# A change to a kernel

A Trainium2 kernel in Tile. Each change is traced through the code before it is run; then its result is given, and at the end why.

## The inputs

From the reference program:

~~~python
D_MODEL = 2048
BATCH = 1
SEQ = 128
DEPTH = 1
DEC_BATCH = 1
DEC_SEQ = 256
PAST_LEN = 128
GRID_W = 64
D_MIX = D_MODEL
D_HY = D_MIX // 2
HY_ORDER = 2
HY_SHORT = 3
HY_BANDS = 16
HY_EMB_DIM = 1 + 2 * HY_BANDS
HY_FILTER_HIDDEN = 64
HY_SIN_FREQ = 1.0
HY_WINDOW_SHIFT = 0.05
HY_DECAY_MIN = 3.07
HY_DECAY_MAX = 15.35
D_GDN = D_MIX - D_HY
GDN_HEADS = 8
GDN_DK = D_GDN // GDN_HEADS
GDN_DV = D_GDN // GDN_HEADS
GDN_SHORT = 3
GDN_CHUNK = 64
W_IN_COLS = 3 * D_HY + 4 * D_GDN + 4 * GDN_HEADS
D_FF = 5632
N_MOD = 9
RMS_EPS = 1e-6
POS_BASE = 10000.0
kernel_name = 'hyena_gdn_macaron_prefix_flow_step'
~~~

The reference program's inputs, by name, type and shape:

~~~text
x_prompt: float32 [1, 128, 2048]
x_sample: float32 [1, 256, 2048]
state_gdn: float32 [1, 1, 2, 8, 128, 128]
c: float32 [1, 2048]
c_ctx: float32 [2048]
ada_w: float32 [1, 2048, 18432]
ada_b: float32 [1, 18432]
norm_pre: float32 [1, 3, 2048]
norm_post: float32 [1, 3, 2048]
ffn_wg: float32 [1, 2, 2048, 5632]
ffn_wu: float32 [1, 2, 2048, 5632]
ffn_wd: float32 [1, 2, 5632, 2048]
w_in: float32 [1, 2048, 7200]
w_out: float32 [1, 2048, 2048]
hy_conv_w: float32 [1, 3, 3072]
hy_f_w1: float32 [1, 33, 64]
hy_f_b1: float32 [1, 64]
hy_f_w2: float32 [1, 64, 64]
hy_f_b2: float32 [1, 64]
hy_f_w3: float32 [1, 64, 4096]
hy_decay: float32 [1, 2, 1024]
hy_bias: float32 [1, 2, 1024]
hy_out_norm: float32 [1, 1024]
gdn_conv_w: float32 [1, 3, 3072]
gdn_a_log: float32 [1, 2, 8]
gdn_dt_bias: float32 [1, 2, 8]
gdn_o_norm: float32 [1, 128]
~~~

## The kernel

This version passes the check below. Parts that the changes do not touch are left out, as marked.

~~~python
import math
from contextlib import ExitStack
import numpy as np
import concourse.bass as bass
import concourse.tile as tile
from concourse import mybir
F32 = mybir.dt.float32
F32R = mybir.dt.float32r
BF16 = mybir.dt.bfloat16
AF = mybir.ActivationFunctionType
ALU = mybir.AluOpType
PSUM = bass.MemoryType.PSUM
DRAM = bass.MemoryType.DRAM
P = 128
D = 2048
KT = D // P
NP_ = 128
NS = 256
T = NP_ + NS
FF = 5632
NBLK = FF // 512
NMOD = 9
DH = 1024
HEADS = 8
EPS = 1e-6
GRID_W = 64
BANDS = 16
HID = 64
PE_ROWS = (0, 2, 3, 5, 7, 8, 10, 12, 13, 15)
LEVELS = (2, 4, 8, 16, 32, 64)
SEG = ((0, NP_), (NP_, T))
_IN = ["x_prompt", "x_sample", "state_gdn", "c", "c_ctx", "ada_w", "ada_b", "norm_pre", "norm_post",
# ... lines 33 to 35 left out
_OUT = [(1, NP_, D), (1, NS, D), (1, 1, 2, HEADS, 128, 128)]
def constants():
    f4 = np.float32
# ... lines 39 to 42 left out
    col = np.tile(np.arange(GRID_W, dtype=f4), rows)
# ... lines 44 to 51 left out
    ident = np.eye(P)
# ... lines 53 to 58 left out
    lv = np.zeros((P, len(LEVELS), 2, P))
    for a, s in enumerate(LEVELS):
        blk, half = i // (2 * s), (i // s) % 2
        for d in range(2):
            lv[:, a, d, :] = (blk[:, None] == blk[None, :]) & (half[:, None] == 1 - d) & (half[None, :] == d)
    one = np.zeros((P, 2, P))
    one[:, 0, :] = -1.0 * ((i[:, None] % 2 == 0) & (i[None, :] == i[:, None] + 1))
    one[:, 1, :] = -1.0 * ((i[:, None] % 2 == 1) & (i[None, :] == i[:, None] - 1))
    c["tri"] = np.concatenate([tri_f, tri_b, strict_f, strict_b], axis=1).astype(f4)
    c["lv"] = np.concatenate([one.reshape(P, -1), lv.reshape(P, -1)], axis=1).astype(f4)
    def dft(n):
        t = np.arange(n)
        f = np.arange(n)
        ang = 2.0 * math.pi * ((t[:, None] * f[None, :]) % (2 * n)) / (2 * n)
        alt = (-1.0) ** t
        im = -np.sin(ang)
        im[:, 0] = alt
        fwd = np.concatenate([np.cos(ang), im], axis=1)
        gr = np.cos(ang.T) / n
        gr[0] *= 0.5
        gi = -np.sin(ang.T) / n
        gi[0] = alt / (2 * n)
        return fwd, np.concatenate([gr, gi], axis=0)
# ... lines 82 to 86 left out
    feats, tt = [], []
# ... lines 88 to 97 left out
class Builder:
    def __init__(self, ctx, tc, ins, outs, dbg=None):
        self.ctx, self.tc, self.nc = ctx, tc, tc.nc
        self.I, self.O = ins, outs
        self.dbg = dbg or {}
        self.side, self.rate, self.credit = None, 0.0, 0.0
    def pool(self, stack, name, bufs=1, **kw):
        return stack.enter_context(self.tc.tile_pool(name=name, bufs=bufs, **kw))
    def dump(self, name, ap):
        if name in self.dbg:
            self.nc.sync.dma_start(out=self.dbg[name], in_=ap)
    def aux(self, name="aux"):
        return self.psa.tile([P, 512], F32, tag="aux", name=name)
    def acc(self):
        return self.psm.tile([P, T], F32, tag="mm", name="mm")
    def split(self, hi, lo, src):
        self.nc.scalar.copy(out=hi, in_=src)
        self.nc.vector.tensor_tensor(out=lo, in0=src, in1=hi, op=ALU.subtract)
    def unit(self, src, cols=256):
# ... lines 117 to 122 left out
        raw = self.wp.tile([P, 4, 256], F32, tag="raw", name="raw", bufs=3)
        self.nc.sync.dma_start(out=raw[:, :nk, :cols], in_=src.rearrange("(k p) n -> p k n", p=P))
        hi = self.wp.tile([P, 4, 256], F32R, tag="hi", name="hi", bufs=3)
        lo = self.wp.tile([P, 4, 256], F32R, tag="lo", name="lo", bufs=3)
        self.split(hi[:, :nk, :cols], lo[:, :nk, :cols], raw[:, :nk, :cols])
        return hi, lo
    def mm3(self, out, w, k, c, xh, xl, first, last):
        hi, lo = w
        t = self.nc.tensor
        t.matmul(out, hi[:, k, c], xh, start=first, stop=False)
        t.matmul(out, hi[:, k, c], xl, start=False, stop=False)
        t.matmul(out, lo[:, k, c], xh, start=False, stop=last)
    def proj(self, mats, xh, xl, order=(0, 1, 2, 3)):
        mats = [(m + (256,))[:3] for m in mats]
        res = [[self.acc() for _ in range(max(1, m[2] // P))] for m in mats]
        for a, kg in enumerate(order):
            us = [self.unit(w[kg * 512:kg * 512 + 512, c0:c0 + n], n) for w, c0, n in mats]
            for k in range(4):
                kk = kg * 4 + k
                for pts, u, m in zip(res, us, mats):
                    for n, pt in enumerate(pts):
                        wd = min(P, m[2])
                        self.mm3(pt[:wd], u, k, slice(n * P, n * P + wd), xh[:, kk], xl[:, kk],
                                 a == 0 and k == 0, a == len(order) - 1 and k == 3)
        return res
    def setup(self):
        nc, I = self.nc, self.I
        cst = self.cst
        base = cst.tile([P, 256], F32, name="base")
        nc.sync.dma_start(out=base, in_=I["base"])
        self.ident, self.ones = base[:, 0:P], base[:, P:2 * P]
        small = cst.tile([P, 4], F32, name="small")
# ... lines 155 to 158 left out
        self.sel = cst.tile([P, 4], F32, name="sel")
        self.pick = cst.tile([P, 2, 32], F32, name="pick")
# ... lines 161 to 166 left out
        mh = cst.tile([P, 16], F32, name="mh")
        nc.vector.memset(mh, -0.5)
        self.mhalf = mh
# ... lines 170 to 181 left out
        vec = cst.tile([P, tot], F32, name="vec")
        self.vec = {}
        o = 0
        with ExitStack() as st:
            rp = self.pool(st, "rows")
            rt = rp.tile([P, ng, P], F32, name="rt")
# ... lines 188 to 201 left out
        cs = cst.tile([P, KT, 32], F32, name="cs")
# ... lines 203 to 206 left out
        self.modT = cst.tile([P, NMOD, 2, KT], F32, name="modT")
        nc.vector.tensor_scalar(out=self.vec["gconv"], in0=self.vec["gconv"], scalar1=0.5, scalar2=None, op0=ALU.mult)
        nc.vector.tensor_scalar(out=self.vec["onorm"], in0=self.vec["onorm"], scalar1=0.5, scalar2=None, op0=ALU.mult)
    def load_x(self, x):
        nc, I = self.nc, self.I
        rows = NS // GRID_W
        with ExitStack() as st:
            pl = self.pool(st, "xl")
            po = pl.tile([P, 8 * (rows + GRID_W)], F32, tag="po", name="po")
# ... lines 216 to 218 left out
            for t in range(3):
                for hf in range(2):
                    c = slice(hf * DH, hf * DH + DH)
                    xt = pl.tile([P, DH], F32, tag="xt", name="xt", bufs=2)
# ... lines 223 to 239 left out
    def ada(self, m, pool, pe=(), acc=None):
# ... lines 241 to 244 left out
        if pe:
            pa = self.psm.tile([P, 512], F32, tag="mm", name="ada")
        if acc is not None:
            acc, extra = acc[:, :2], acc[:, 2]
        else:
            acc = pool.tile([P, 2, D], F32, tag="acc", name="acc", bufs=1)
        for kt in range(KT):
            for hf in range(2):
                if pe and (2 * kt + hf) % 6 < 2:
                    aw = extra[:, hf * DH:hf * DH + DH]
                else:
                    aw = pool.tile([P, DH], F32, tag="aw", name="aw", bufs=4 if pe else 2)
# ... lines 257 to 279 left out
        sb = pool.tile([P, 512], F32, tag="asb", name="asb", bufs=1)
        nc.scalar.copy(out=sb, in_=pa)
        pt = self.aux()
# ... lines 283 to 290 left out
    def drain_side(self):
        while self.side is not None:
            if next(self.side, self) is self:
                self.side = None
    def rms(self, pool, get, n, const, dim_tag):
        nc = self.nc
        ps = self.aux("sums")
        for i in range(n):
            sq = pool.tile([P, T], F32, tag="sq", name="sq", bufs=5)
# ... lines 300 to 302 left out
        sb = pool.tile([P, T], F32, tag="sq", name="ssb", bufs=5)
        nc.vector.tensor_copy(out=sb, in_=ps[:, :T])
        pt = self.aux("tok")
        for t in range(3):
            nc.tensor.matmul(pt[:, t:t + 1], sb[:, t * P:t * P + P], const, start=True, stop=True)
        r = pool.tile([P, 4], F32, tag="r4", name="r4", bufs=2)
# ... lines 309 to 311 left out
    def coef(self, pool, i):
        ab = pool.tile([P, 2, KT], F32, tag="ab", name="ab", bufs=2)
        g = self.vec["pre"][:, i * KT:i * KT + KT]
        for v in range(2):
            self.nc.vector.scalar_tensor_tensor(out=ab[:, v], in0=self.modT[:, 3 * i + 1, v], scalar=1.0, in1=g,
                                                op0=ALU.add, op1=ALU.mult)
        return ab
    def modulate(self, pool, i, k, ab, x, rb, hh, hl):
        nc = self.nc
        h = pool.tile([P, T], F32, tag="h", name="h", bufs=3)
        nc.vector.tensor_tensor(out=h, in0=x[:, k], in1=rb[:, :T], op=ALU.mult)
        for v, (a, b) in enumerate(SEG):
            nc.scalar.activation(out=h[:, a:b], in_=h[:, a:b], func=AF.Identity,
                                 bias=self.modT[:, 3 * i, v, k:k + 1], scale=ab[:, v, k:k + 1])
        self.split(hh[:, k], hl[:, k], h)
    def operands(self):
        return (self.big.tile([P, KT, T], F32R, tag="b24", name="hh"),
                self.big.tile([P, KT, T], F32R, tag="b24", name="hl"))
    def prenorm(self, pool, x, i):
        rb = self.rms(pool, lambda k: x[:, k], KT, self.c_d, "d")
        ab = self.coef(pool, i)
        hh, hl = self.operands()
        for k in range(KT):
            self.modulate(pool, i, k, ab, x, rb, hh, hl)
        return hh, hl
    def fold_start(self, pool, x, i, half, last=False):
        nc = self.nc
        pg = pool.tile([P, 2, KT], F32, tag="pg", name="pg", bufs=1)
# ... lines 340 to 344 left out
        if not last:
            for k in range(KT):
                sq = pool.tile([P, T], F32, tag="sq", name="sq", bufs=5)
                nc.scalar.activation(out=sq, in_=x[:, k], func=AF.Square)
                self.add_sum(3, k, sq)
    def add_sum(self, q, k, sq):
        self.nc.tensor.matmul(self.f["ps"][32 * q:32 * q + 32, :T], self.ones[:, :32], sq, start=k == 0, stop=k == KT - 1)
    def fold(self, k, y):
        nc, f = self.nc, self.f
        sq = f["pool"].tile([P, T], F32, tag="sq", name="sq", bufs=5)
# ... lines 355 to 360 left out
        xy = f["pool"].tile([P, T], F32, tag="sq", name="xy", bufs=5)
        nc.gpsimd.tensor_tensor(out=xy, in0=y, in1=f["x"][:, k], op=ALU.mult)
        sy = f["pool"].tile([P, T], F32, tag="sq", name="sy", bufs=5)
        nc.scalar.activation(out=sy, in_=y, func=AF.Square)
        return sums + [(1, k, xy), (2, k, sy)]
    def spread(self, r):
        rb = self.aux("rb")
        for t in range(3):
            self.nc.tensor.matmul(rb[:, t * P:t * P + P], r[:, t:t + 1].to_broadcast([P, P]), self.ident, start=True, stop=True)
        return rb
    def fold_end(self):
        nc, f = self.nc, self.f
        tt, ts, st = nc.vector.tensor_tensor, nc.vector.tensor_scalar, nc.vector.scalar_tensor_tensor
        n = 32 if f["last"] else P
        sb = f["pool"].tile([P, T], F32, tag="sq", name="ssb", bufs=5)
        nc.vector.tensor_copy(out=sb[:n], in_=f["ps"][:n, :T])
        pt = self.aux("tok")
# ... lines 378 to 380 left out
        r = f["pool"].tile([P, 3, 3], F32, tag="r3", name="r3", bufs=1)
        r1, r2, s = r[:, 0], r[:, 1], r[:, 2]
        ts(out=s, in0=m[:, :, 0], scalar1=EPS, scalar2=None, op0=ALU.add)
# ... lines 384 to 386 left out
        tt(out=s, in0=m[:, :, 2], in1=r1, op=ALU.mult)
        st(out=s, in0=m[:, :, 1], scalar=2.0, in1=s, op0=ALU.mult, op1=ALU.add)
        tt(out=s, in0=s, in1=r1, op=ALU.mult)
        st(out=s, in0=s, scalar=EPS, in1=m[:, :, 3], op0=ALU.add, op1=ALU.add)
        nc.gpsimd.tensor_tensor(out=r2, in0=s, in1=self.mhalf[:, :3], op=ALU.pow)
        return r1, r2
    def bridge(self, pool, x, y, i):
        nc = self.nc
        ab = self.coef(pool, i)
        r1, r2 = self.fold_end()
        b1, b2 = self.spread(r1), self.spread(r2)
        hh, hl = self.operands()
        for k in range(KT):
            w = pool.tile([P, T], F32, tag="h", name="w", bufs=3)
            nc.vector.tensor_tensor(out=w, in0=y[:, k], in1=b1[:, :T], op=ALU.mult)
            nc.gpsimd.tensor_tensor(out=x[:, k], in0=x[:, k], in1=w, op=ALU.add)
            self.modulate(pool, i, k, ab, x, b2, hh, hl)
        return hh, hl
    def ffn(self, l, x, hh, hl, last=False):
        nc = self.nc
        wg, wu, wd = (self.I[n][0, l] for n in ("ffn_wg", "ffn_wu", "ffn_wd"))
        yacc = self.big.tile([P, KT, T], F32, tag="b24", name="yacc")
        def up_gate(j):
            gh = self.gp.tile([P, 4, T], F32R, tag="gh", name="gh", bufs=2)
            gl = self.gp.tile([P, 4, T], F32R, tag="gl", name="gl", bufs=2)
            for pp in range(2):
# ... lines 413 to 418 left out
                for n in range(2):
                    i = pp * 2 + n
                    sg = self.gp.tile([P, T], F32, tag="sg", name="sg", bufs=2)
                    nc.scalar.activation(out=sg, in_=pg[n], func=AF.Silu)
                    gt = self.gp.tile([P, T], F32, tag="gt", name="gt", bufs=2)
# ... lines 424 to 461 left out
    def emit_start(self, x):
        nc = self.nc
        self.xt = self.big.tile([P, 3, D], F32, tag="b24", name="xt")
        self.yt = self.big.tile([P, 3, D], F32, tag="b24", name="yt")
        for k in range(KT):
            self.by_token(self.xt, k, x[:, k])
    def by_token(self, dst, k, src):
        pt = self.aux()
        for t in range(3):
            self.nc.tensor.transpose(pt[:, t * P:t * P + P], src[:, t * P:t * P + P], self.ident)
        self.nc.scalar.copy(out=dst[:, :, k * P:k * P + P], in_=pt[:, :T].rearrange("p (t f) -> p t f", t=3))
    def emit(self, k, y):
        self.by_token(self.yt, k, y)
    def emit_end(self):
        nc = self.nc
        r1, _ = self.fold_end()
        for t in range(3):
            dst = self.O[0][0] if t == 0 else self.O[1][0, (t - 1) * P:t * P]
            for hf in range(2):
                c = slice(hf * DH, hf * DH + DH)
                nc.vector.scalar_tensor_tensor(out=self.xt[:, t, c], in0=self.yt[:, t, c], scalar=r1[:, t:t + 1],
                                               in1=self.xt[:, t, c], op0=ALU.mult, op1=ALU.add)
                nc.sync.dma_start(out=dst[:, c], in_=self.xt[:, t, c])
    def sine(self, pool, out, x, bias):
        nc = self.nc
        n = x.shape[0]
        a = pool.tile([P, T], F32, tag="sin", name="sa", bufs=2)
        k = pool.tile([P, T], F32, tag="sin", name="sk", bufs=2)
# ... lines 490 to 502 left out
    def filters(self, pool):
        nc, I = self.nc, self.I
        cst = self.cst
        fe = pool.tile([P, T], F32, tag="sin", name="fe", bufs=2)
        nc.sync.dma_start(out=fe[:1 + 2 * BANDS], in_=I["feats"])
        wm = pool.tile([HID, 2 * HID + 2], F32, tag="wm", name="wm")
# ... lines 509 to 512 left out
        tn = pool.tile([P, 3], F32, tag="tn", name="tn")
        nc.sync.dma_start(out=tn, in_=I["tneg"])
        fwd = pool.tile([P, 10 * P], F32, tag="fwd", name="fwd")
        nc.sync.dma_start(out=fwd, in_=I["fwd"])
        fp, fs = fwd[:, :2 * P], fwd[:, 2 * P:].rearrange("p (k f) -> p k f", k=2)
        w3 = self.big.tile([P, 6 * DH], F32, tag="b24", name="w3")
# ... lines 519 to 522 left out
        h1 = pool.tile([HID, T], F32, tag="h1", name="h1")
        h2 = pool.tile([HID, T], F32, tag="h2", name="h2")
# ... lines 525 to 530 left out
        self.nrm = cst.tile([P, 2, 2, 8], F32, name="nrm")
        self.ny = self.dram.tile([2, 2, DH], F32, name="ny")
        self.spec = self.dram.tile([2, 4, P, 3, 2, 256], F32, name="spec")
        hsd2 = self.big.tile([P, 2, 2, 3, 512], F32, tag="b24", name="hsd")
        for o in range(2):
            pn = self.psm.tile([P, 512], F32, tag="mm", name="pn")
            for half in range(2):
                cs = slice(half * 512, half * 512 + 512)
                hsd = hsd2[:, half]
                ab = pool.tile([P, 3, 512], F32, tag="fab", name="fab", bufs=1)
                for t in range(3):
                    win = pool.tile([P, 512], F32, tag="win", name="win", bufs=2)
                    nc.scalar.activation(out=win, in_=dec[:, o, cs], func=AF.Exp, scale=tn[:, t:t + 1])
                    hf = []
                    for d in range(2):
# ... lines 546 to 548 left out
                        h = pool.tile([P, 512], F32, tag=f"fh{d}", name="fh", bufs=1)
# ... lines 550 to 565 left out
                for slot in range(3):
                    ev = pool.tile([P, 2, 512], F32, tag="fev", name="fev", bufs=2)
# ... lines 568 to 581 left out
                for gi, ks in enumerate(((0,), (1, 2))):
# ... lines 583 to 586 left out
                    er = pool.tile([1, 512], F32, tag="er", name="er", bufs=1)
# ... lines 588 to 590 left out
    def conv3(self, u, pt, w):
        nc = self.nc
        nc.scalar.activation(out=u, in_=pt, func=AF.Identity, scale=w(1))
        for a, b in SEG:
            nc.vector.scalar_tensor_tensor(out=u[:, a + 1:b], in0=pt[:, a:b - 1], scalar=w(0), in1=u[:, a + 1:b],
                                           op0=ALU.mult, op1=ALU.add)
            nc.vector.scalar_tensor_tensor(out=u[:, a:b - 1], in0=pt[:, a + 1:b], scalar=w(2), in1=u[:, a:b - 1],
                                           op0=ALU.mult, op1=ALU.add)
    def gates(self, pl, pt):
        nc, I = self.nc, self.I
        sb = pl.tile([32, T], F32, tag="gsb", name="gsb")
# ... lines 602 to 606 left out
        prm = pl.tile([P, 2, 2, HEADS], F32, tag="gprm", name="gprm")
# ... lines 608 to 610 left out
        mk = lambda nm: pl.tile([P, 2, 3, HEADS], F32, tag=nm, name=nm)
        x, e, s, s2, g, beta = (mk(n) for n in ("gx", "ge", "gs", "gs2", "gg", "gbeta"))
        tt, ts, st = nc.vector.tensor_tensor, nc.vector.tensor_scalar, nc.vector.scalar_tensor_tensor
# ... lines 614 to 617 left out
        ts(out=beta, in0=beta, scalar1=1.0, scalar2=None, op0=ALU.add)
        nc.vector.reciprocal(out=beta, in_=beta)
        nc.scalar.activation(out=e, in_=x, func=AF.Abs)
        ts(out=e, in0=e, scalar1=80.0, scalar2=None, op0=ALU.min)
        nc.scalar.activation(out=e, in_=e, func=AF.Exp, scale=-1.0)
        ts(out=s, in0=e, scalar1=2.0, scalar2=None, op0=ALU.add)
        nc.vector.reciprocal(out=s, in_=s)
        tt(out=s, in0=s, in1=e, op=ALU.mult)
        tt(out=s2, in0=s, in1=s, op=ALU.mult)
        ts(out=e, in0=s2, scalar1=2.0 / 17.0, scalar2=2.0 / 15.0, op0=ALU.mult, op1=ALU.add)
# ... lines 628 to 630 left out
        tt(out=e, in0=e, in1=s, op=ALU.mult)
        st(out=g, in0=x, scalar=0.0, in1=e, op0=ALU.max, op1=ALU.add)
# ... lines 633 to 644 left out
        tt(out=flat(ekd), in0=pc[:, 48:96], in1=flat(cp), op=ALU.subtract)
        nc.scalar.activation(out=flat(egc), in_=pc[:, 0:48], func=AF.Exp)
        nc.scalar.activation(out=flat(egl), in_=pc[:, 48:96], func=AF.Exp)
        nc.scalar.activation(out=ekd, in_=ekd, func=AF.Exp)
        negc = mk("negc")
        ts(out=negc, in0=egc, scalar1=-1.0, scalar2=None, op0=ALU.mult)
        self.gd = dict(g=g, beta=beta, egc=egc, egl=egl, ekd=ekd, negc=negc)
    def gdn_pair(self, pl, p, hh, hl, ymix):
        nc, I = self.nc, self.I
        tt, ts, st = nc.vector.tensor_tensor, nc.vector.tensor_scalar, nc.vector.scalar_tensor_tensor
        mm = nc.tensor.matmul
        win = I["w_in"][0]
        gcv = self.vec["gconv"]
        if p == 0:
            self.gbuf = self.big.tile([P, 2, 8, T], F32, tag="b24", name="gbuf")
        gb = self.gbuf[:, p % 2]
        qkv = gb[:, 0:4].rearrange("p (i h) t -> p i h t", i=2)
        ktok = gb[:, 4:6].rearrange("p a (b k) -> p (a b) k", k=P).rearrange("p (t h) k -> p t h k", t=3)
        vtok = gb[:, 6:8].rearrange("p a (b k) -> p (a b) k", k=P).rearrange("p (t h) k -> p t h k", t=3)
        vT = pl.tile([P, 2, T], F32, tag="vT", name="vT", bufs=1)
        for i in range(3):
            pts, = self.proj([(win, 3 * DH + i * DH + p * 256)], hh, hl)
            for n in range(2):
# ... lines 668 to 670 left out
                th = pl.tile([P, T], F32, tag="th", name="th", bufs=2)
# ... lines 672 to 674 left out
        for i in range(2):
            for n in range(2):
                sq = pl.tile([P, T], F32, tag="th", name="gsq", bufs=2)
# ... lines 678 to 686 left out
        nk = pl.tile([P, 2, 3, 2], F32, tag="nk", name="nk", bufs=2)
        rk = pl.tile([P, 2, 3, 2], F32, tag="rk", name="rk", bufs=2)
        fl = lambda a: a.rearrange("p i t h -> p (i t h)")
        ts(out=fl(nk), in0=pn[:, :12], scalar1=EPS, scalar2=None, op0=ALU.add)
        nc.gpsimd.tensor_tensor(out=fl(rk), in0=fl(nk), in1=self.mhalf[:, :12], op=ALU.pow)
        tt(out=nk, in0=nk, in1=rk, op=ALU.mult)
        sqk = nk[:, 1]
        hs = slice(2 * p, 2 * p + 2)
        g = {k: v[:, :, :, hs] for k, v in self.gd.items()}
        sc = pl.tile([P, 3, 2, 3, 2], F32, tag="sc", name="sc", bufs=2)
        cj, bk, kd_s = sc[:, 0], sc[:, 1], sc[:, 2]
# ... lines 698 to 701 left out
        for i, dst in ((1, ktok), (2, vtok)):
            for n in range(2):
                pt = self.aux()
                for t in range(3):
                    nc.tensor.transpose(pt[:, t * P:t * P + P], (qkv[:, 1, n] if i == 1 else vT[:, n])[:, t * P:t * P + P],
                                        self.ident)
                src = pt[:, :T].rearrange("p (t k) -> p t k", t=3)
                if i == 1:
                    nc.scalar.copy(out=dst[:, :, n], in_=src)
                else:
                    tt(out=dst[:, :, n], in0=src, in1=sqk[:, :, n:n + 1].to_broadcast([P, 3, P]), op=ALU.mult)
        dts, att = [], []
        for t in range(3):
            tok = slice(t * P, t * P + P)
            dt, at_ = self.gdn_inverse(pl, t, tok, qkv, g, cj, rk)
            dts.append(dt)
            att.append(at_)
        def vnew(t_of, rhs):
            pv = self.aux("pv")
            for d in range(2):
                for h in range(2):
                    u = d * 2 + h
                    mm(pv[:, u * P:u * P + P], dts[t_of(d)][:, u], rhs(d, h), start=True, stop=True)
            vn = pl.tile([P, 4, P], F32, tag="vn", name="vn", bufs=2)
            for d in range(2):
                tt(out=vn[:, 2 * d:2 * d + 2], in0=pv[:, d * 256:d * 256 + 256].rearrange("p (h v) -> p h v", h=2),
                   in1=bk[:, d, t_of(d)].unsqueeze(2).to_broadcast([P, 2, P]), op=ALU.mult)
            return vn
        def state(t_of, vn, old):
            kd = pl.tile([P, 4, P], F32, tag="kd", name="kd", bufs=1)
            for d in range(2):
                tt(out=kd[:, 2 * d:2 * d + 2], in0=ktok[:, t_of(d)],
                   in1=kd_s[:, d, t_of(d)].unsqueeze(2).to_broadcast([P, 2, P]), op=ALU.mult)
            pS = self.aux("pS")
            for u in range(4):
                mm(pS[:, u * P:u * P + P], kd[:, u], vn[:, u], start=True, stop=True)
            S = pl.tile([P, 4, P], F32, tag="S", name="S", bufs=2)
            if old is None:
                nc.scalar.copy(out=S, in_=pS.rearrange("p (u v) -> p u v", u=4))
            else:
                for d in range(2):
                    for h in range(2):
                        u = d * 2 + h
                        st(out=S[:, u], in0=old[:, u], scalar=g["egl"][:, d, t_of(d), h:h + 1], in1=pS[:, u * P:u * P + P],
                           op0=ALU.mult, op1=ALU.add)
            return S
        osum = pl.tile([P, 3, 2, P], F32, tag="osum", name="osum", bufs=1)
# ... lines 749 to 751 left out
        for h in range(2):
            for d in range(2):
                mm(po[:, h * P:h * P + P], att[0][:, d * 2 + h], vn[:, d * 2 + h], start=d == 0, stop=d == 1)
        nc.scalar.copy(out=osum[:, 0], in_=po[:, :256].rearrange("p (h v) -> p h v", h=2))
        S = state(z0, vn, None)
        for d in range(2):
            nc.sync.dma_start(out=self.O[2][0, 0, d, hs].rearrange("h k v -> k h v"), in_=S[:, 2 * d:2 * d + 2])
        S = pl.tile([P, 4, P], F32, tag="S", name="S", bufs=2)
        for d in range(2):
            nc.sync.dma_start(out=S[:, 2 * d:2 * d + 2], in_=I["state_gdn"][0, 0, d, hs].rearrange("h k v -> k h v"))
        for step in range(2):
            t_of = lambda d: 1 + (step if d == 0 else 1 - step)
            pk, pq = self.aux("pk"), self.aux("pq")
            for d in range(2):
# ... lines 766 to 770 left out
            v2 = pl.tile([P, 4, P], F32, tag="kd", name="v2", bufs=1)
            qs = pl.tile([P, 4, P], F32, tag="qs", name="qs", bufs=1)
# ... lines 773 to 783 left out
            for d in range(2):
                os_ = osum[:, t_of(d)]
                pod = po[:, d * 256:d * 256 + 256].rearrange("p (h v) -> p h v", h=2)
                if step == 0:
                    tt(out=os_, in0=pod, in1=qs[:, 2 * d:2 * d + 2], op=ALU.add)
                else:
                    tt(out=qs[:, 2 * d:2 * d + 2], in0=pod, in1=qs[:, 2 * d:2 * d + 2], op=ALU.add)
                    tt(out=os_, in0=os_, in1=qs[:, 2 * d:2 * d + 2], op=ALU.add)
            if step == 0:
                S = state(t_of, vn, S)
        ss = pl.tile([P, 3, 3, 2], F32, tag="ss", name="ss", bufs=2)
        rq, ssum, fac = ss[:, 0], ss[:, 1], ss[:, 2]
        ts(out=rq, in0=rk[:, 0], scalar1=P ** -0.5, scalar2=None, op0=ALU.mult)
        for t in range(3):
            for h in range(2):
                junk = pl.tile([P, P], F32, tag="junk", name="junk", bufs=1)
                nc.scalar.activation(out=junk, in_=osum[:, t, h], func=AF.Square, accum_out=ssum[:, t, h:h + 1])
        tt(out=fac, in0=rq, in1=rq, op=ALU.mult)
        tt(out=fac, in0=fac, in1=ssum, op=ALU.mult)
        ts(out=fac, in0=fac, scalar1=1.0 / P, scalar2=EPS, op0=ALU.mult, op1=ALU.add)
        f6 = lambda a: a.rearrange("p t h -> p (t h)")
        nc.gpsimd.tensor_tensor(out=f6(fac), in0=f6(fac), in1=self.mhalf[:, :6], op=ALU.pow)
        tt(out=fac, in0=fac, in1=rq, op=ALU.mult)
        tt(out=osum, in0=osum, in1=fac.unsqueeze(3).to_broadcast([P, 3, 2, P]), op=ALU.mult)
        for h in range(2):
            pt = self.aux()
            for t in range(3):
                nc.tensor.transpose(pt[:, t * P:t * P + P], osum[:, t, h], self.ident)
            nc.scalar.activation(out=ymix[:, 8 + 2 * p + h], in_=pt[:, :T], func=AF.Identity, scale=self.vec["onorm"])
    def gdn_gate(self, pl, p, hh, hl, ymix):
        nc = self.nc
        z, = self.proj([(self.I["w_in"][0], 6 * DH + p * 256)], hh, hl)
        for n in range(2):
            zs = pl.tile([P, T], F32, tag="th", name="zs", bufs=2)
            nc.scalar.activation(out=zs, in_=z[n], func=AF.Tanh, scale=0.5)
            nc.vector.scalar_tensor_tensor(out=zs, in0=zs, scalar=1.0, in1=z[n], op0=ALU.add, op1=ALU.mult)
            y = ymix[:, 8 + 2 * p + n]
            nc.vector.tensor_tensor(out=y, in0=y, in1=zs, op=ALU.mult)
    def gdn_inverse(self, pl, t, tok, qkv, g, cj, rk):
        nc = self.nc
        mm = nc.tensor.matmul
        tt, ts, st = nc.vector.tensor_tensor, nc.vector.tensor_scalar, nc.vector.scalar_tensor_tensor
        pe = self.aux("pe")
        gm = pl.tile([P, 4, P], F32, tag="gm", name="gm", bufs=1)
        for d in range(2):
            for h in range(2):
                u = d * 2 + h
                ts(out=gm[:, u], in0=self.strict[d], scalar1=g["g"][:, d, t, h:h + 1], scalar2=None, op0=ALU.mult)
                mm(pe[:, u * P:u * P + P], gm[:, u], self.tri[d], start=True, stop=True)
        et = pl.tile([P, 4, P], F32, tag="et", name="et", bufs=1)
        nc.scalar.activation(out=et, in_=pe.rearrange("p (u i) -> p u i", u=4), func=AF.Exp)
        for d in range(2):
            sgn = 1 if d == 0 else -1
            nc.gpsimd.affine_select(out=et[:, 2 * d:2 * d + 2], in_=et[:, 2 * d:2 * d + 2], pattern=[[0, 2], [sgn, P]],
                                    compare_op=ALU.is_ge, fill=0.0, base=0, channel_multiplier=-sgn)
        pg = self.aux("pg")
        for h in range(2):
            mm(pg[:, h * 256:h * 256 + 256], qkv[:, 1, h, tok], qkv[:, 0:2, h, tok], start=True, stop=True)
        at = pl.tile([P, 4, P], F32, tag="at", name="at", bufs=2)
        att = pl.tile([P, 4, P], F32, tag="att", name="att", bufs=4)
        for d in range(2):
            for h in range(2):
                u = d * 2 + h
                st(out=at[:, u], in0=pg[:, h * 256 + P:h * 256 + 256], scalar=cj[:, d, t, h:h + 1], in1=et[:, u],
                   op0=ALU.mult, op1=ALU.mult)
                st(out=att[:, u], in0=pg[:, h * 256:h * 256 + P], scalar=rk[:, 1, t, h:h + 1], in1=et[:, u],
                   op0=ALU.mult, op1=ALU.mult)
        dt = pl.tile([P, 4, P], F32, tag="dt", name="dt", bufs=4)
        dm = pl.tile([P, 4, P], F32, tag="dm", name="dm", bufs=2)
        for d in range(2):
            us = slice(2 * d, 2 * d + 2)
            tt(out=dt[:, us], in0=at[:, us], in1=self.one[:, d:d + 1].to_broadcast([P, 2, P]), op=ALU.mult)
        tt(out=dt, in0=dt, in1=self.ident.unsqueeze(1).to_broadcast([P, 4, P]), op=ALU.add)
        pb = self.aux("pb")
        p3 = pb.rearrange("p (u i) -> p u i", u=4)
        def flip(dst, src):
            for u in range(4):
                nc.tensor.transpose(p3[:, u], src[:, u], self.ident)
            nc.scalar.copy(out=dst, in_=p3)
        flip(dm, dt)
        for a, s in enumerate(LEVELS):
            for u in range(4):
                mm(p3[:, u], at[:, u], dm[:, u], start=True, stop=True)
            zc = pl.tile([P, 4, P], F32, tag="zc", name="zc", bufs=2)
            tt(out=zc.rearrange("p (d h) i -> p d h i", d=2), in0=p3.rearrange("p (d h) i -> p d h i", d=2),
               in1=self.lv[:, a].unsqueeze(2).to_broadcast([P, 2, 2, P]), op=ALU.mult)
            if a + 1 < len(LEVELS):
                for u in range(4):
                    mm(p3[:, u], dt[:, u], zc[:, u], start=True, stop=True)
                tt(out=dm, in0=dm, in1=p3, op=ALU.subtract)
                flip(dt, dm)
            else:
                for u in range(4):
                    mm(p3[:, u], zc[:, u], dt[:, u], start=True, stop=True)
                tt(out=dt, in0=dt, in1=p3, op=ALU.subtract)
        return dt, att
    def long_conv(self, pl, u, o, q):
        nc = self.nc
        mm = nc.tensor.matmul
        tt, st = nc.vector.tensor_tensor, nc.vector.scalar_tensor_tensor
        sp = pl.tile([P, 3, 2, 256], F32, tag="sp", name="sp", bufs=1)
        nc.sync.dma_start(out=sp, in_=self.spec[o, q])
        ny = pl.tile([1, 2, 256], F32, tag="ny", name="ny", bufs=2)
        nc.sync.dma_start(out=ny, in_=self.ny[o:o + 1, :, q * 256:q * 256 + 256])
        tok = pl.tile([P, 3, 256], F32, tag="tok", name="tok", bufs=2)
# ... lines 889 to 908 left out
        w = pl.tile([P, 3, 256], F32, tag="w", name="w", bufs=1)
        for slot in range(3):
# ... lines 911 to 913 left out
            w2 = pl.tile([P, 256], F32, tag="w2", name="w2", bufs=2)
# ... lines 915 to 920 left out
        for d in range(2):
# ... lines 922 to 924 left out
            for e in range(2):
                mm(py[:, 0:P], yf[:, 2, e, ds_], self.gp_[:, e], start=e == 0, stop=e == 1)
            for n, (e, f) in enumerate(((0, 0), (0, 1), (1, 0), (1, 1))):
                mm(py[:, P:T], yf[:, f, e, ds_], self.gs[:, e * 2 + f], start=n == 0, stop=n == 3)
            nc.scalar.activation(out=u[:, d], in_=u[:, d], func=AF.Identity, scale=hb[:, o * 8 + c:o * 8 + c + 1])
            for v, (a, b) in enumerate(SEG):
                st(out=u[:, d, a:b], in0=py[:, a:b], scalar=self.nrm[:, o, v, c:c + 1], in1=u[:, d, a:b],
                   op0=ALU.mult, op1=ALU.add)
    def hyena(self, pl, gt, hh, hl, ymix):
        nc = self.nc
        win = self.I["w_in"][0]
        hcv = self.vec["hconv"]
        cv = pl.tile([P, 20 * P], F32, tag="cv", name="cv")
        nc.sync.dma_start(out=cv[:, :10 * P], in_=self.I["fwd"])
        nc.sync.dma_start(out=cv[:, 10 * P:], in_=self.I["inv"])
        self.fp, self.fs = cv[:, :2 * P], cv[:, 2 * P:10 * P].rearrange("p (k f) -> p k f", k=2)
        self.gp_ = cv[:, 10 * P:12 * P].rearrange("p (e t) -> p e t", e=2)
        self.gs = cv[:, 12 * P:].rearrange("p (f t) -> p f t", f=4)
        self.hbuf = self.big.tile([P, 2, 2, 3, 2, 256], F32, tag="b24", name="hbuf")
        self.turn = 0
        cur = {}
        def part(i, q, pts=None):
            if pts is None:
                pts, = self.proj([(win, i * DH + q * 256)], hh, hl)
            u = pl.tile([P, 2, T], F32, tag=f"hx{min(i, 1)}", name="hx", bufs=3)
            for n in range(2):
                c = i * 8 + q * 2 + n
                self.conv3(u[:, n], pts[n], lambda j: hcv[:, j * 24 + c:j * 24 + c + 1])
                if i:
                    out = u[:, n] if i == 1 else ymix[:, q * 2 + n]
                    nc.vector.tensor_tensor(out=out, in0=u[:, n], in1=cur[q][:, n], op=ALU.mult)
            if i < 2:
                self.long_conv(pl, u, i, q)
                cur[q] = u
        ab, v0, v1 = self.proj([(win, 7 * DH, 32), (win, 0), (win, 256)], hh, hl)
        part(0, 0, v0)
        part(0, 1, v1)
        self.gates(gt, ab[0])
        for i, q in ((1, 0), (0, 2), (1, 1), (2, 0), (0, 3), (1, 2), (2, 1), (1, 3), (2, 2), (2, 3)):
            part(i, q)
        rb = self.rms(pl, lambda k: ymix[:, k], 8, self.c_dh, "dh")
        hn = self.vec["hnorm"]
        for k in range(8):
            nc.vector.scalar_tensor_tensor(out=ymix[:, k], in0=ymix[:, k], scalar=hn[:, k:k + 1], in1=rb[:, :T],
                                           op0=ALU.mult, op1=ALU.mult)
    def run(self):
        nc, tc, ctx, I = self.nc, self.tc, self.ctx, self.I
        self.cst = self.pool(ctx, "cst")
        self.wp = self.pool(ctx, "wp")
        self.dram = self.pool(ctx, "dram", space=DRAM)
        self.big = self.pool(ctx, "big", bufs=4)
        x = self.big.tile([P, KT, T], F32, tag="b24", name="x")
        xd = self.dram.tile([P, KT, T], F32, name="xd")
        y = None
        gst = ExitStack()
        with ExitStack() as st:
            self.psm = self.pool(st, "psm0", bufs=5, space=PSUM)
            self.psa = self.pool(st, "psa0", bufs=3, space=PSUM)
            with ExitStack() as s2:
# ... lines 984 to 989 left out
                with ExitStack():
                    acc = self.big.tile([P, 3, D], F32, tag="b24", name="acc0")
# ... lines 992 to 997 left out
            with ExitStack() as s2:
                self.gp = self.pool(s2, "ffn1")
                ap = self.pool(s2, "ada1")
                def rest():
                    for m in range(2, NMOD - 1):
                        yield from self.ada(m, ap)
                hh, hl = self.prenorm(self.gp, x, 0)
                self.dump("hh", hh)
                self.side, self.rate, self.credit = rest(), 32.0 * 6 / 250.0, 0.0
                y = self.ffn(0, x, hh, hl)
                self.rate = 0.0
                self.dump("y1", y)
                hh, hl = self.bridge(self.gp, x, y, 1)
                self.dump("x1", x)
                nc.sync.dma_start(out=xd, in_=x)
            gt = self.pool(gst, "gtab")
            tab = gt.tile([P, 4 * P], F32, name="tab")
            nc.sync.dma_start(out=tab, in_=I["tri"])
            self.tri = [tab[:, 0:P], tab[:, P:2 * P]]
            self.strict = [tab[:, 2 * P:3 * P], tab[:, 3 * P:4 * P]]
            nl = len(LEVELS) + 1
            lv = gt.tile([P, nl, 2, P], BF16, name="lv")
            with ExitStack() as s2:
                lf = self.pool(s2, "lf").tile([P, nl, 2, P], F32, name="lf")
                nc.sync.dma_start(out=lf, in_=I["lv"].rearrange("p (a d c) -> p a d c", a=nl, d=2))
                nc.gpsimd.tensor_copy(out=lv, in_=lf)
            self.one, self.lv = lv[:, 0], lv[:, 1:]
            ymix = self.big.tile([P, KT, T], F32, tag="b24", name="ymix")
            with ExitStack() as s2:
                self.hyena(self.pool(s2, "hy"), gt, hh, hl, ymix)
            self.dump("yhy", ymix[:, :8])
        with ExitStack() as st:
            self.psm = self.pool(st, "psm2", bufs=4, space=PSUM)
            self.psa = self.pool(st, "psa2", bufs=4, space=PSUM)
            with ExitStack() as s2:
                s2.enter_context(gst)
                pl = self.pool(s2, "gdn")
                for p in range(HEADS // 2):
                    self.gdn_pair(pl, p, hh, hl, ymix)
                for p in range(HEADS // 2):
                    self.gdn_gate(pl, p, hh, hl, ymix)
                self.dump("ymix", ymix)
                yh = self.big.tile([P, KT, T], F32R, tag="b24", name="yh")
                yl = self.big.tile([P, KT, T], F32R, tag="b24", name="yl")
                for k in range(KT):
                    self.split(yh[:, k], yl[:, k], ymix[:, k])
                first = self.proj([(I["w_out"][0], 0)], yh, yl)
            self.gp = self.pool(st, "ffn2")
            yo = self.big.tile([P, KT, T], F32, tag="b24", name="yo")
            x = self.big.tile([P, KT, T], F32, tag="b24", name="x")
            nc.sync.dma_start(out=x, in_=xd)
            self.fold_start(self.gp, x, 1, 1.0)
            for pr in range(8):
# ... lines 1051 to 1062 left out
def program(tc, ins, outs, dbg=None):
    with ExitStack() as ctx:
        Builder(ctx, tc, ins, outs, dbg).run()
def kernel(**inputs):
# ... lines 1067 to 1072 left out
    for name, a in given.items():
        a = np.ascontiguousarray(a)
        arrays[f"in_{name}_dram"] = a
        ins[name] = nc.dram_tensor(f"in_{name}_dram", a.shape, mybir.dt.from_np(a.dtype), kind="ExternalInput").ap()
    for i, shape in enumerate(_OUT):
        outs.append(nc.dram_tensor(f"out_{i}_dram", shape, F32, kind="ExternalOutput").ap())
    with tile.TileContext(nc) as tc:
        program(tc, ins, outs)
    r = run_bass_kernel_spmd(nc, [arrays], core_ids=[0])
    return tuple(r.results[0][f"out_{i}_dram"] for i in range(len(_OUT)))
TC_ARGS=dict(schedule_with_timeline_sim=True)
~~~

## The check

Each version is built for the chip and then run in the instruction-level simulator with its race detector on. The run must end, and the outputs must be finite and agree with the reference within bounds. A version can fail by a data race, a semaphore race, a deadlock, NaN or inf, wrong values, a read of memory that it has not written, or a refusal by the build. The simulator fills memory that was never written with NaN and refuses most reads of bytes that still belong to an earlier tile. Tile gives a tile its slot at its first write; tiles of one tag take their slots in the order in which the code first writes them, while other ready work may be reordered; a deadlock over slots is found when the kernel is built. The race detector takes semaphore waits and drains, with what follows from them, as order. Queue order serves between TensorE's matmuls and transposes, except in the row-tile case below; on another engine it does not order a compute instruction's write after an earlier compute instruction's read, whatever the distance. It also counts as data races, when nothing orders them, two engines on one PSUM bank and 32-partition quadrant, reads included; two matmuls from different row tiles of one tiling mode into one bank and quadrant; and two Pool instructions in which different Q7 cores both read or both write the same 16 partitions, the cores being counted from each operand's start partition. A wait on an engine's compute instruction covers its earlier compute instructions. Most reads of SBUF or PSUM bytes last written under another tensor's name are refused, padding included.

## Change 1, to the kernel above

~~~diff
--- before.py
+++ after.py
@@ -1,5 +1,7 @@
+import itertools
 import math
 from contextlib import ExitStack
+import ml_dtypes
 import numpy as np
 import concourse.bass as bass
 import concourse.tile as tile
@@ -65,7 +67,7 @@
     one[:, 0, :] = -1.0 * ((i[:, None] % 2 == 0) & (i[None, :] == i[:, None] + 1))
     one[:, 1, :] = -1.0 * ((i[:, None] % 2 == 1) & (i[None, :] == i[:, None] - 1))
     c["tri"] = np.concatenate([tri_f, tri_b, strict_f, strict_b], axis=1).astype(f4)
-    c["lv"] = np.concatenate([one.reshape(P, -1), lv.reshape(P, -1)], axis=1).astype(f4)
+    c["lv"] = np.concatenate([one.reshape(P, -1), lv.reshape(P, -1)], axis=1).astype(ml_dtypes.bfloat16)
     def dft(n):
         t = np.arange(n)
         f = np.arange(n)
@@ -649,7 +651,7 @@
         negc = mk("negc")
         ts(out=negc, in0=egc, scalar1=-1.0, scalar2=None, op0=ALU.mult)
         self.gd = dict(g=g, beta=beta, egc=egc, egl=egl, ekd=ekd, negc=negc)
-    def gdn_pair(self, pl, p, hh, hl, ymix):
+    def gdn_pair(self, pl, p, hh, hl):
         nc, I = self.nc, self.I
         tt, ts, st = nc.vector.tensor_tensor, nc.vector.tensor_scalar, nc.vector.scalar_tensor_tensor
         mm = nc.tensor.matmul
@@ -710,6 +712,13 @@
                     nc.scalar.copy(out=dst[:, :, n], in_=src)
                 else:
                     tt(out=dst[:, :, n], in0=src, in1=sqk[:, :, n:n + 1].to_broadcast([P, 3, P]), op=ALU.mult)
+        return dict(p=p, qkv=qkv, ktok=ktok, vtok=vtok, g=g, cj=cj, bk=bk, kd_s=kd_s, rk=rk, hs=hs)
+    def gdn_scan(self, pl, c, ymix):
+        nc, I = self.nc, self.I
+        tt, ts, st = nc.vector.tensor_tensor, nc.vector.tensor_scalar, nc.vector.scalar_tensor_tensor
+        mm = nc.tensor.matmul
+        p, qkv, ktok, vtok, g, cj, bk, kd_s, rk, hs = (
+            c[k] for k in ("p", "qkv", "ktok", "vtok", "g", "cj", "bk", "kd_s", "rk", "hs"))
         dts, att = [], []
         for t in range(3):
             tok = slice(t * P, t * P + P)
@@ -755,10 +764,10 @@
         nc.scalar.copy(out=osum[:, 0], in_=po[:, :256].rearrange("p (h v) -> p h v", h=2))
         S = state(z0, vn, None)
         for d in range(2):
-            nc.sync.dma_start(out=self.O[2][0, 0, d, hs].rearrange("h k v -> k h v"), in_=S[:, 2 * d:2 * d + 2])
+            nc.gpsimd.dma_start(out=self.O[2][0, 0, d, hs].rearrange("h k v -> k h v"), in_=S[:, 2 * d:2 * d + 2])
         S = pl.tile([P, 4, P], F32, tag="S", name="S", bufs=2)
         for d in range(2):
-            nc.sync.dma_start(out=S[:, 2 * d:2 * d + 2], in_=I["state_gdn"][0, 0, d, hs].rearrange("h k v -> k h v"))
+            nc.gpsimd.dma_start(out=S[:, 2 * d:2 * d + 2], in_=I["state_gdn"][0, 0, d, hs].rearrange("h k v -> k h v"))
         for step in range(2):
             t_of = lambda d: 1 + (step if d == 0 else 1 - step)
             pk, pq = self.aux("pk"), self.aux("pq")
@@ -809,16 +818,15 @@
             pt = self.aux()
             for t in range(3):
                 nc.tensor.transpose(pt[:, t * P:t * P + P], osum[:, t, h], self.ident)
-            nc.scalar.activation(out=ymix[:, 8 + 2 * p + h], in_=pt[:, :T], func=AF.Identity, scale=self.vec["onorm"])
+            y = ymix[:, 2 * p + h]
+            st(out=y, in0=pt[:, :T], scalar=self.vec["onorm"], in1=y, op0=ALU.mult, op1=ALU.mult)
     def gdn_gate(self, pl, p, hh, hl, ymix):
         nc = self.nc
         z, = self.proj([(self.I["w_in"][0], 6 * DH + p * 256)], hh, hl)
         for n in range(2):
             zs = pl.tile([P, T], F32, tag="th", name="zs", bufs=2)
             nc.scalar.activation(out=zs, in_=z[n], func=AF.Tanh, scale=0.5)
-            nc.vector.scalar_tensor_tensor(out=zs, in0=zs, scalar=1.0, in1=z[n], op0=ALU.add, op1=ALU.mult)
-            y = ymix[:, 8 + 2 * p + n]
-            nc.vector.tensor_tensor(out=y, in0=y, in1=zs, op=ALU.mult)
+            nc.vector.scalar_tensor_tensor(out=ymix[:, 2 * p + n], in0=zs, scalar=1.0, in1=z[n], op0=ALU.add, op1=ALU.mult)
     def gdn_inverse(self, pl, t, tok, qkv, g, cj, rk):
         nc = self.nc
         mm = nc.tensor.matmul
@@ -839,8 +847,7 @@
         pg = self.aux("pg")
         for h in range(2):
             mm(pg[:, h * 256:h * 256 + 256], qkv[:, 1, h, tok], qkv[:, 0:2, h, tok], start=True, stop=True)
-        at = pl.tile([P, 4, P], F32, tag="at", name="at", bufs=2)
-        att = pl.tile([P, 4, P], F32, tag="att", name="att", bufs=4)
+        at, att = self.ring["at"](), self.ring["att"]()
         for d in range(2):
             for h in range(2):
                 u = d * 2 + h
@@ -848,8 +855,7 @@
                    op0=ALU.mult, op1=ALU.mult)
                 st(out=att[:, u], in0=pg[:, h * 256:h * 256 + P], scalar=rk[:, 1, t, h:h + 1], in1=et[:, u],
                    op0=ALU.mult, op1=ALU.mult)
-        dt = pl.tile([P, 4, P], F32, tag="dt", name="dt", bufs=4)
-        dm = pl.tile([P, 4, P], F32, tag="dm", name="dm", bufs=2)
+        dt, dm = self.ring["dt"](), self.ring["dm"]()
         for d in range(2):
             us = slice(2 * d, 2 * d + 2)
             tt(out=dt[:, us], in0=at[:, us], in1=self.one[:, d:d + 1].to_broadcast([P, 2, P]), op=ALU.mult)
@@ -864,7 +870,7 @@
         for a, s in enumerate(LEVELS):
             for u in range(4):
                 mm(p3[:, u], at[:, u], dm[:, u], start=True, stop=True)
-            zc = pl.tile([P, 4, P], F32, tag="zc", name="zc", bufs=2)
+            zc = self.ring["zc"]()
             tt(out=zc.rearrange("p (d h) i -> p d h i", d=2), in0=p3.rearrange("p (d h) i -> p d h i", d=2),
                in1=self.lv[:, a].unsqueeze(2).to_broadcast([P, 2, 2, P]), op=ALU.mult)
             if a + 1 < len(LEVELS):
@@ -930,7 +936,7 @@
             for v, (a, b) in enumerate(SEG):
                 st(out=u[:, d, a:b], in0=py[:, a:b], scalar=self.nrm[:, o, v, c:c + 1], in1=u[:, d, a:b],
                    op0=ALU.mult, op1=ALU.add)
-    def hyena(self, pl, gt, hh, hl, ymix):
+    def hyena(self, pl, gt, hh, hl, ymix, x, xd):
         nc = self.nc
         win = self.I["w_in"][0]
         hcv = self.vec["hconv"]
@@ -940,6 +946,8 @@
         self.fp, self.fs = cv[:, :2 * P], cv[:, 2 * P:10 * P].rearrange("p (k f) -> p k f", k=2)
         self.gp_ = cv[:, 10 * P:12 * P].rearrange("p (e t) -> p e t", e=2)
         self.gs = cv[:, 12 * P:].rearrange("p (f t) -> p f t", f=4)
+        for k in range(KT):
+            nc.gpsimd.dma_start(out=xd[:, k], in_=x[:, k])
         self.hbuf = self.big.tile([P, 2, 2, 3, 2, 256], F32, tag="b24", name="hbuf")
         self.turn = 0
         cur = {}
@@ -1009,7 +1017,6 @@
                 self.dump("y1", y)
                 hh, hl = self.bridge(self.gp, x, y, 1)
                 self.dump("x1", x)
-                nc.sync.dma_start(out=xd, in_=x)
             gt = self.pool(gst, "gtab")
             tab = gt.tile([P, 4 * P], F32, name="tab")
             nc.sync.dma_start(out=tab, in_=I["tri"])
@@ -1017,30 +1024,44 @@
             self.strict = [tab[:, 2 * P:3 * P], tab[:, 3 * P:4 * P]]
             nl = len(LEVELS) + 1
             lv = gt.tile([P, nl, 2, P], BF16, name="lv")
-            with ExitStack() as s2:
-                lf = self.pool(s2, "lf").tile([P, nl, 2, P], F32, name="lf")
-                nc.sync.dma_start(out=lf, in_=I["lv"].rearrange("p (a d c) -> p a d c", a=nl, d=2))
-                nc.gpsimd.tensor_copy(out=lv, in_=lf)
+            nc.sync.dma_start(out=lv, in_=I["lv"].rearrange("p (a d c) -> p a d c", a=nl, d=2))
             self.one, self.lv = lv[:, 0], lv[:, 1:]
             ymix = self.big.tile([P, KT, T], F32, tag="b24", name="ymix")
             with ExitStack() as s2:
-                self.hyena(self.pool(s2, "hy"), gt, hh, hl, ymix)
+                self.hyena(self.pool(s2, "hy"), gt, hh, hl, ymix, x, xd)
             self.dump("yhy", ymix[:, :8])
+            yd = self.dram.tile([P, 8, T], F32, name="yd")
+            for k in range(8):
+                nc.gpsimd.dma_start(out=yd[:, k], in_=ymix[:, k])
         with ExitStack() as st:
             self.psm = self.pool(st, "psm2", bufs=4, space=PSUM)
             self.psa = self.pool(st, "psa2", bufs=4, space=PSUM)
             with ExitStack() as s2:
                 s2.enter_context(gst)
                 pl = self.pool(s2, "gdn")
-                for p in range(HEADS // 2):
-                    self.gdn_pair(pl, p, hh, hl, ymix)
-                for p in range(HEADS // 2):
-                    self.gdn_gate(pl, p, hh, hl, ymix)
-                self.dump("ymix", ymix)
+                yg = self.big.tile([P, KT, T], F32, tag="b24", name="yg")
+                more = yg[:, 8:].rearrange("p a (b c) -> p (a b) c", c=P).rearrange("p (n u) c -> p n u c", u=4)
+                self.ring = {}
+                for i, (nm, n, extra) in enumerate((("at", 2, 1), ("dm", 2, 1), ("dt", 4, 2), ("att", 4, 2), ("zc", 3, 0))):
+                    own = pl.tile([P, n, 4, P], F32, tag=nm, name=nm)
+                    o = (0, 1, 2, 4, 6)[i]
+                    self.ring[nm] = itertools.cycle([own[:, j] for j in range(n)] + [more[:, o + j] for j in range(extra)]).__next__
+                npair = HEADS // 2
+                for p in range(npair):
+                    c = self.gdn_pair(pl, p, hh, hl)
+                    if p < npair - 1:
+                        self.gdn_gate(pl, p, hh, hl, yg)
+                    self.gdn_scan(pl, c, yg)
+                    if p == npair - 1:
+                        self.gdn_gate(pl, p, hh, hl, yg)
                 yh = self.big.tile([P, KT, T], F32R, tag="b24", name="yh")
                 yl = self.big.tile([P, KT, T], F32R, tag="b24", name="yl")
-                for k in range(KT):
-                    self.split(yh[:, k], yl[:, k], ymix[:, k])
+                for k in range(8):
+                    y = self.gbuf[:, 0, k]
+                    nc.sync.dma_start(out=y, in_=yd[:, k])
+                    self.split(yh[:, k], yl[:, k], y)
+                for k in range(8):
+                    self.split(yh[:, 8 + k], yl[:, 8 + k], yg[:, k])
                 first = self.proj([(I["w_out"][0], 0)], yh, yl)
             self.gp = self.pool(st, "ffn2")
             yo = self.big.tile([P, KT, T], F32, tag="b24", name="yo")
~~~

### Trace

1. The hunks in diff order.
- Imports: `itertools`, `ml_dtypes`.
- `constants`: `c["lv"]` becomes bfloat16.
- `gdn_pair` loses `ymix` and ends with a dict; the rest becomes `gdn_scan(pl, c, ymix)`.
- The state output store and the state load move from `nc.sync` to `nc.gpsimd`.
- End of scan: the ScalarE write of `ymix[:, 8 + 2 * p + h]` becomes a VectorE multiply by `y = ymix[:, 2 * p + h]`, in place.
- `gdn_gate`: writes the gate straight into `ymix[:, 2 * p + n]`, with no multiply.
- `gdn_inverse`: `at`, `att`, `dt`, `dm`, `zc` come from `self.ring`.
- `hyena`: takes `x, xd` and issues 16 per-k stores on `nc.gpsimd`; the single sync store in `run` goes.
- `lv`: loaded directly as BF16; pool `lf` goes.
- `run`: `yd` in DRAM with 8 stores; `yg` on tag `b24`; rings; new pair/gate/scan order; the splits read `gbuf[:, 0, k]` and `yg`.

2. `lv` values. They are 0, 1 and -1, exact in bfloat16. The source is bf16 and the tile is BF16, so the sync DMA does not cast; the Trainium skill ties casting DMAs to GpSimd only, and none is left here. The width is nl·2·128 = 7·256 = 1792 columns on both sides. Part of `kernel` is left out, so array handling there is not visible. The printed lines raise no conflict.

3. `b24` slots, four of them. After `bridge` the holders are x, yacc, hh, hl. yacc is last read in `bridge`, so `hbuf` can take its slot. x is now read by the 16 stores at the head of `hyena`. Those stores come before any write of `ymix` (first in `part(2, 0)`), and they depend only on x. Is there a cycle? The stores wait for nothing that `ymix` or `hbuf` holds, so x is released and `ymix` follows it.

4. Second phase. `gbuf` takes `hbuf`'s slot. `yg` needs `ymix`'s slot, whose last readers are the 8 stores `out=yd[:, k], in_=ymix[:, k]`. Hyena writes `ymix[:, 0..7]` before them. hh, hl, gbuf, yg make four. `yh` and `yl` are first written in the splits after the last gate, the last reader of hh and hl. `yo` and the new x then follow gbuf and yg. No slot cycle appears.

5. `xd` and `yd` coverage. `xd[:, k]` for k = 0..15 is the whole tile, and `in_=xd` later reads it all. `yd[:, k]` for k = 0..7 is read for the same k. Both are tiles, so the waits on the stores are derived from the access history.

6. `more`. `yg[:, 8:]` is [128, 8, 384]. Its 8·3 = 24 blocks of 128 split into n = 6, u = 4. Extras: at uses 0, dm 1, dt 2–3, att 4–5, and zc asks for none at offset 6. No index exceeds 5, and no two rings overlap. These columns are apart from `yg[:, 0:8]`.

7. Ring lifetimes. at has 3 entries, dm 3, dt 6, att 6, zc 3. One scan draws three dt and three att and keeps all three. Pair 0 holds dt 0..2, pair 1 holds 3..5, pair 2 again 0..2. Pair 0's last reads precede pair 2's writes in program order, so tracked dependencies cover the reuse. zc draws six per inverse, each dead before three draws later. Each entry is [P, 4, P], as the old tiles were. Within an inverse each is written fully before it is read: `at` by four `st`, `dt` by two `tt`, `dm` by `flip`.

8. Space. Old total for these tags: 2+2+4+4+2 = 14 blocks of 2048 B; new own blocks: 2+2+4+4+3 = 15. The growth is 2 KiB. The full sum cannot be formed from printed lines.

9. The dict. Names used in the printed scan are p, qkv, ktok, vtok, g, cj, bk, kd_s, rk, hs, and all are carried. `rk`, `sc` and `nk` have two buffers and one pair in progress at a time. Lines 749 to 751, 766 to 770 and 773 to 783 are left out and are not guessed at.

10. State DMAs on GpSimd. F32 to F32, plain, and legal on SWDGE. The store reads S and the load writes the next S, in the second slot; reuse is ordered by generated waits.

11. New VectorE operation at the end of scan: in0 is `pt` in PSUM, in1 is SBUF, scalar `onorm` is [P, 1] in SBUF. Only one tensor input is in PSUM, which the skill allows for VectorE. The output is SBUF. Legal.

12. Who writes `yg[:, 2p + h]` before the scan reads it? For p = 0: `if p < npair - 1` is 0 < 3, so the gate writes `yg[:, 0]` and `yg[:, 1]`, and the scan then reads and multiplies them. For p = 1 the gate writes 2 and 3 first; for p = 2 it writes 4 and 5 first. All three products are right.

13. The last trip, p = 3. `3 < 3` is false, so no gate runs before `self.gdn_scan(pl, c, yg)`. The scan executes `st(out=y, in0=pt[:, :T], scalar=..., in1=y, ...)` with `y = yg[:, 6]`, then `yg[:, 7]`. Has anything written these columns under `yg`? Earlier gates wrote 0..5, earlier scans 0..5, and the rings only columns 8..15. The old `ymix` tile, which wrote columns 0..7 in what may be the same slot, is another name. Nothing printed writes 6 or 7 first.

14. Could the scheduler place the gate first? The gate comes after the scan in program order and writes the same `yg[:, 6 + n]`. It is therefore recorded as a write after the scan's read and write, and cannot pass them. The read of unwritten bytes happens on every schedule.

15. Consequence past that read: the gate at p = 3 plainly overwrites `yg[:, 6]` and `yg[:, 7]`, so the scan's product for heads 6 and 7 would be lost and the values wrong. This stands behind the refused read.

16. Remaining places. `gbuf[:, 0, k]` is [P, T], with k up to 7 of 8. Its last users are pair 2's, since pair 3 uses half 1, so the sync loads wait on those. Each load precedes its split through the tile's history. Splits cover `yh` 0..7 and 8..15.

17. Weighing. Slots, shapes, dtypes and engines close. The gate/scan order at the last pair makes `in1=yg[:, 6]` a read of bytes never written under `yg`, certain and first met; the lost product comes second. The forecast is a refusal of that read.

Verdict before the run: it reads memory that it has not written, or goes out of bounds (chance of passing: 3 in 100).

### Result

The version read memory that it had not written, or went out of bounds.

~~~text
RuntimeError: Attempt to read data for sbuf tensor yg_13507 (id: 1637) accessed memory that's potentially conflicting with
  - ymix_11067 (line 1029, 
~~~

## Trying a fix

Step 13 found this fault: `yg_13507` (id 1637) is the tensor read, at `yg[:, 6]`, and `ymix_11067`, to which line 1029 belongs, the earlier holder. The message is cut after that line number. Step 15's overwrite needs the same repair: the last gate before its scan.

~~~diff
--- before.py
+++ after.py
@@ -1050,9 +1050,6 @@
                 for p in range(npair):
                     c = self.gdn_pair(pl, p, hh, hl)
-                    if p < npair - 1:
-                        self.gdn_gate(pl, p, hh, hl, yg)
+                    self.gdn_gate(pl, p, hh, hl, yg)
                     self.gdn_scan(pl, c, yg)
-                    if p == npair - 1:
-                        self.gdn_gate(pl, p, hh, hl, yg)
                 yh = self.big.tile([P, KT, T], F32R, tag="b24", name="yh")
                 yl = self.big.tile([P, KT, T], F32R, tag="b24", name="yl")
~~~

Every pair's gate now writes `yg[:, 2 * p + n]` before its scan multiplies those columns, so columns 6 and 7 are written under `yg` and keep their product. No tile or buffer count changes: the `b24` holders stay four, and `yh` and `yl` still follow the last gate. What remains is a second fault behind the first, in the later loads from `yd` or in left-out lines; that weighs little. Chance of passing: 88 in 100.

The patched version passed the check.

The run confirms that the patched version passes the check; it was not run on a chip. The patch cures the fault: columns 6 and 7 now get the gate first and keep the scan's product. It gives up one part of the change, the last pair's gate placed behind its scan. The rest of the change stands; no run tested its hunks one by one.

## Why change 1 failed

The deciding rule is the check's: most reads of SBUF or PSUM bytes last written under another tensor's name are refused, and the scan's VectorE read of `yg[:, 6]` is one of them. Before the change the scan wrote its columns outright and `gdn_gate` multiplied them in a later loop, so a late gate was right for every pair. The change swapped those roles but kept the late gate for p = 3.

A chip would be harmed (not run): by the code, the late gate overwrites columns 6 and 7 with the bare gate, so the GDN result of heads 6 and 7 never reaches `w_out`.

The trace in hindsight. The forecast was right. Steps 13 and 14 decided it, and both hold.

The recounts hold: `more` gives 8·3 = 24 blocks, so n = 6; the old tags total 14 blocks and the new ones 15; a scan draws three of six `dt` entries. The message bears out step 13's surmise that `yg` lies over the old `ymix`.

Step 2 left array handling in `kernel` open and step 9 the omitted scan lines. The patch touches neither, so its pass settles both as far as the check goes.

To carry over. When an edit turns a plain write into an in-place multiply and its partner into the plain write, check on every loop trip, the special-cased last one included, that the new writer comes before the multiply.
